# A change to a kernel

A Trainium2 kernel in Tile. Each change is traced through the code before it is run; then its result is given, and at the end why.

## The inputs

From the reference program:

~~~python
D_MODEL = 2048
BATCH = 1
SEQ = 256
DEPTH = 2
GRID_W = 64
N_MIXERS = 2
HEAD_DIM = 128
A_HEADS = 16
A_KV_HEADS = 4
ROPE_THETA = 10000.0
A_Q_BLOCK = 128
A_QKV_WIDTH = (A_HEADS + 2 * A_KV_HEADS) * HEAD_DIM
B_GROUPS = ((128, 1), (512, 4), (2048, 16))
B_HEADS_PER_GROUP = 8
B_Q_BLOCK = 64
B_WIDTH = len(B_GROUPS) * B_HEADS_PER_GROUP * HEAD_DIM
B_QKV_WIDTH = 3 * B_WIDTH
REL_BUCKETS = 32
REL_MAX_DISTANCE = 1024
D_FF = 5632
CONV_WIDTH = 3
EPS = 1e-6
NEG_INF = -1e30
N_A_LAYERS = (DEPTH + 1) // 2
N_B_LAYERS = DEPTH // 2
kernel_name = "hybrid_axial_gqa_dilated_convffn_encoder"
_drawn_inputs = setup_inputs
def setup_inputs(seed: int = 0) -> dict:
    key = jax.random.key(seed)
    ks = jax.random.split(key, 16)
    f32 = jnp.float32
    nrm = lambda k, shape, sc: jax.random.normal(k, shape, f32) * sc
    return {
        "x": jax.random.normal(ks[0], (BATCH, SEQ, D_MODEL), f32),
        "a_w_qkv": nrm(ks[1], (N_A_LAYERS, D_MODEL, A_QKV_WIDTH), D_MODEL ** -0.5),
        "a_w_o": nrm(ks[2], (N_A_LAYERS, A_HEADS * HEAD_DIM, D_MODEL), (A_HEADS * HEAD_DIM) ** -0.5),
        "a_q_gain": 1.0 + nrm(ks[3], (N_A_LAYERS, HEAD_DIM), 0.02),
        "a_k_gain": 1.0 + nrm(ks[4], (N_A_LAYERS, HEAD_DIM), 0.02),
        "b_w_qkv": nrm(ks[5], (N_B_LAYERS, D_MODEL, B_QKV_WIDTH), D_MODEL ** -0.5),
        "b_w_o": nrm(ks[6], (N_B_LAYERS, B_WIDTH, D_MODEL), B_WIDTH ** -0.5),
        "rel_bias": nrm(ks[7], (REL_BUCKETS, len(B_GROUPS) * B_HEADS_PER_GROUP), 0.5),
        "mix_norm": 1.0 + nrm(ks[8], (DEPTH, D_MODEL), 0.02),
        "ffn_norm": 1.0 + nrm(ks[9], (DEPTH, D_MODEL), 0.02),
        "w_up": nrm(ks[10], (DEPTH, D_MODEL, 2 * D_FF), D_MODEL ** -0.5),
        "conv_w": nrm(ks[11], (DEPTH, CONV_WIDTH, 2 * D_FF), CONV_WIDTH ** -0.5),
        "conv_b": nrm(ks[12], (DEPTH, 2 * D_FF), 0.01),
        "w_down": nrm(ks[13], (DEPTH, D_FF, D_MODEL), D_FF ** -0.5),
        "final_norm": 1.0 + nrm(ks[14], (D_MODEL,), 0.02),
    }
def setup_inputs(seed=0):
    import zlib
    import numpy as np
    out = dict(_drawn_inputs(seed))
    spreads = {}
    factors = {'a_q_gain': 8.0,
     'a_k_gain': 8.0,
     'mix_norm': 8.0,
     'conv_b': 5.507,
     'final_norm': 21.625,
     'ffn_norm': 4.929,
     'rel_bias': 3.565}
    for name, (base, spread) in spreads.items():
        noise = np.random.default_rng([zlib.crc32(name.encode()), seed]).standard_normal(out[name].shape)
        drawn = base * np.exp(spread * noise) if base else spread * noise
        out[name] = __import__('jax').numpy.asarray(drawn.astype(out[name].dtype))
    for name, factor in factors.items():
        out[name] = (out[name] * factor).astype(out[name].dtype)
    return out
~~~

## The kernel

This version passes the check below. Parts that the changes do not touch are left out, as marked.

~~~python
from contextlib import ExitStack
from functools import partial
import concourse.bass as bass
import concourse.tile as tile
from concourse import mybir
from concourse._compat import with_exitstack
F32 = mybir.dt.float32
F32R = mybir.dt.float32r
AF = mybir.ActivationFunctionType
ALU = mybir.AluOpType
AX = mybir.AxisListType
P = 128
D = 2048
NT = 256
NKT = D // P
EPS = 1e-6
NPAIR = 11
NROW = 32 * NPAIR
HALVES = ((0, 6), (6, 11))
SCALE = 128.0 ** -0.5
NRAW, NHL = 4, 4
AHEAD = 60
UP = 2, 4, 6, 8
MIX = (0, 1), (0, 2), (1, 1), (1, 2)
MIX_ORDER = (1, 0), (2, 0), (3, 0), (1, 1), (2, 1), (0, None), (3, 1)
EVEN = range(0, 16, 2)
UP_ORDER = (1, 0), (2, 0), (3, 0), (0, None), (1, 1), (2, 1), (3, 1)
NWARM = 11
QC = [(q, c) for q in range(4) for c in range(4)]
BY_POOL, BY_ACT, BY_DVE = QC[:7], QC[7:13], QC[13:]
@with_exitstack
def tile_encoder(ctx: ExitStack, tc: tile.TileContext, x, xT, w_a, w_ao, q_gain, k_gain, w_b, w_bo,
                 rel_bias, gains, w_up, conv, w_down, final_norm, rope, ident_c, onehot, out):
    nc = tc.nc
    PS = bass.MemoryType.PSUM
    cpool = ctx.enter_context(tc.tile_pool(name="cpool", bufs=1))
    hpool = ctx.enter_context(tc.tile_pool(name="hpool", bufs=1))
    spool = ctx.enter_context(tc.tile_pool(name="spool", bufs=1))
    small = ctx.enter_context(tc.tile_pool(name="small", bufs=2))
    accp = ctx.enter_context(tc.tile_pool(name="accp", bufs=4, space=PS))
    psp = ctx.enter_context(tc.tile_pool(name="psp", bufs=4, space=PS))
    dpool = ctx.enter_context(tc.tile_pool(name="dpool", bufs=1, space=bass.MemoryType.DRAM))
    ident = cpool.tile([P, P], F32, name="ident")
    gain = cpool.tile([P, 4, NKT], F32, name="gain")
    nhalf = cpool.tile([P, 8], F32, name="nhalf")
    act0 = cpool.tile([P, 8], F32, name="act0")
    nc.gpsimd.memset(nhalf, -0.5)
    nc.scalar.dma_start(gain, gains)
    nc.scalar.activation(act0, nhalf, AF.Copy)
    nc.gpsimd.dma_start(ident, ident_c)
    h = hpool.tile([P, 2, D], F32, name="h")
    small.tile([P, 8], F32, name="space", bufs=1)
    uid = [0]
    def nm(s):
        uid[0] += 1
        return f"{s}_{uid[0]}"
    def ps_tile():
        return psp.tile([P, 512], F32, tag="ps", name=nm("ps"))
    turn = [0]
    def copy(o, i):
        turn[0] ^= 1
        if turn[0]:
            nc.scalar.activation(o, i, AF.Copy)
        else:
            nc.vector.tensor_copy(o, i)
    pending, spare, beside = [], [], []
    def start(gen):
        if next(gen, StopIteration) is not StopIteration:
            pending.append(gen)
    def step(mid=False):
        if mid:
            beside[:] = [g for g in beside if next(g, StopIteration) is not StopIteration]
            return
        while pending:
            if next(pending[0], StopIteration) is not StopIteration:
                return
            pending.pop(0)
        if spare and next(spare[0], StopIteration) is StopIteration:
            spare.pop(0)
    def drain(keep=0):
        while len(pending) > keep or beside:
            step(True)
            if len(pending) > keep:
                step()
    extra, count = [None], [0]
    def raw_tile():
        count[0] += 1
        if extra[0] and count[0] % 3 == 0:
            pool, tags = extra[0]
            tags.append(tags.pop(0))
            return pool.tile([P, 2, 512], F32, tag=tags[0], name=nm("raw"), bufs=2 if len(tags) == 1 else 1)
        return spool.tile([P, 2, 512], F32, tag="raw", name=nm("raw"), bufs=NRAW)
    newest, evac = [None], [None]
    def of_m(x, m):
        return x[m] if isinstance(x, tuple) else x[:, m * P:(m + 1) * P]
    def feed(accs, lhs, kg, wap, first, last, by_m=False, pieces=1, mid=None, begun=()):
        raws, w = [], 2048 // pieces
        for i in range(max(pieces, 2)):
            if pieces < 4 or i % 2 == 0:
                raws.append(raw_tile())
            w = min(w, 1024)
            r = raws[-1].rearrange("p a c -> p (a c)")
            k = i % 2 if pieces == 4 else 0
# ... lines 104 to 106 left out
        def mms(order):
            for m, kt in order:
                (wh, wl), j = hls[kt // 2], kt % 2
                xh, xl = lhs[4 * kg + kt][:2]
                st, sp = first and kt == 0 and m not in begun, last and kt == 3
                xh, xl = of_m(xh, m), of_m(xl, m)
                nc.tensor.matmul(accs[m], xh, wh[:, j, :], start=st, stop=False)
                nc.tensor.matmul(accs[m], xh, wl[:, j, :], start=False, stop=False)
                nc.tensor.matmul(accs[m], xl, wh[:, j, :], start=False, stop=sp)
        hls = []
        for s in range(2):
            wh = spool.tile([P, 2, 512], F32R, tag="wh", name=nm("wh"), bufs=NHL)
            wl = spool.tile([P, 2, 512], F32R, tag="wl", name=nm("wl"), bufs=NHL)
# ... lines 120 to 132 left out
    def new_acc():
        return [accp.tile([P, 512], F32, tag="acc", name=nm("acc")) for _ in range(2)]
    def project(w, n, lhs, kgs, by_m=False):
        accs = new_acc()
        for i, kg in enumerate(kgs):
            end = i == len(kgs) - 1
            feed(accs, lhs, kg, w[n, kg], i == 0, end, by_m and end)
        return accs
    def fast_unit(acc, pick, wap0, wap1, begun, end, spot):
        def load(wap, i):
            r = raw_tile()
            nc.sync.dma_start(r.rearrange("p a c -> p (a c)"), wap[:, i * 1024:(i + 1) * 1024])
            return r
# ... lines 146 to 148 left out
        for i, (q, r) in enumerate(((1, b11), (2, b21), (3, b22), (5, t1), (7, b12), (6, t2), (4, t4))):
            wh = spool.tile([P, 2, 512], F32R, tag="wh", name=nm("wh"), bufs=NHL)
            wl = spool.tile([P, 2, 512], F32R, tag="wl", name=nm("wl"), bufs=NHL)
# ... lines 152 to 157 left out
            for j in range(2):
                st = q not in begun and j == 0
                sp = q in end and j == 1
                a, b = (x[j] if isinstance(x, tuple) else x[:, j] for x in (xh, xl))
                nc.tensor.matmul(acc[q], a, wh[:, j], start=st, stop=False)
                nc.tensor.matmul(acc[q], a, wl[:, j], start=False, stop=False)
                nc.tensor.matmul(acc[q], b, wh[:, j], start=False, stop=sp)
            begun.add(q)
            if spot is not None:
                step(i % 2 == 0)
    def fold(acc, n0, n1, one, two):
        def hs(m, n):
            return h[:, m, n * 512:(n + 1) * 512]
# ... lines 171 to 185 left out
    def pair(wd, ns, lhs, order, spot, folds, post, hurry=0, ready=None):
        (a2, a4), (a3, a8) = new_acc(), new_acc()
        acc, begun = {2: a2, 3: a3, 4: a4, 8: a8}, set()
        sides = [a2, a4], [a3, a8]
        fasts = [kg for kg, side in order if side is None]
        added = []
        def finish(side):
            add_residual(sides[side], ns[side])
            added.append(side)
        def closing():
            yield from fold(acc, *ns, *folds())
            for side in range(2 if post else 0):
                yield
                while side not in added:
                    yield
                post(ns[side])
        for i, (kg, side) in enumerate(order):
            while ready is not None and kg not in ready:
                step()
            if side is None:
                if kg == fasts[0]:
                    while beside:
                        step(True)
                    while ready is not None and "u" not in ready:
                        step()
                    acc.update({q: ps_tile() for q in (1, 5, 6, 7)})
                later = {s for _, s in order[i + 1:]}
                end = [q for q, s in ((1, None), (5, None), (6, None), (7, None), (2, 0), (4, 0), (3, 1))
                       if not later & {None, s}]
                fast_unit(acc, lhs[-1 - kg], wd[ns[0], kg], wd[ns[1], kg], begun, end, spot)
                if kg == fasts[-1]:
                    beside.append(closing())
                    if 0 not in later:
                        finish(0)
                continue
            mine = ((2, 4), (3, 8))[side]
            end = not any(s in (side, None) for _, s in order[i + 1:])
            feed(sides[side], lhs, kg, wd[ns[side], kg], not begun.issuperset(mine), end,
                 begun=[m for m in range(2) if mine[m] in begun])
            begun.update(mine)
# ... lines 226 to 230 left out
    def project_last(w, n, lhs, kgs, first_done, last_done):
# ... lines 232 to 235 left out
        for kg in kgs[-2:]:
            hls = []
            for i in range(2):
                raw = raw_tile()
                wh, wl = (spool.tile([P, 2, 512], F32R, tag=t, name=nm(t), bufs=NHL) for t in ("wh", "wl"))
# ... lines 241 to 246 left out
        def mms(o, m, cols, kg, hls, first, last):
            for kt in range(4):
                (wh, wl), j = hls[kt // 2], kt % 2
                xh, xl = lhs[4 * kg + kt][:2]
                xh, xl = of_m(xh, m), of_m(xl, m)
                nc.tensor.matmul(o, xh, wh[:, j, cols], start=first and kt == 0, stop=False)
                nc.tensor.matmul(o, xh, wl[:, j, cols], start=False, stop=False)
                nc.tensor.matmul(o, xl, wh[:, j, cols], start=False, stop=last and kt == 3)
# ... lines 255 to 282 left out
    def split_in_order(hi, lo, src):
        tc.keep_in_program_order(nc.scalar.activation(hi, src, AF.Copy))
        tc.keep_in_program_order(nc.vector.tensor_tensor(lo, src, hi.bitcast(F32), ALU.subtract))
    def split(hi, lo, src):
        if lo is None:
            copy(hi, src)
            return
        nc.scalar.activation(hi, src, AF.Copy)
        nc.vector.tensor_tensor(lo, src, hi.bitcast(F32), ALU.subtract)
    def split_scaled(hi, lo, src, sc):
        nc.scalar.activation(hi, src, AF.Copy, scale=sc)
        if lo is None:
            return
        nc.vector.scalar_tensor_tensor(lo, src, sc, hi.bitcast(F32), ALU.mult, ALU.subtract)
    def mm3(o, lhsT, rhs, ls, rs, start, stop):
        (lh, ll), (rh, rl) = lhsT, rhs
        if ll is None:
            nc.tensor.matmul(o, lh[ls], rh[rs], start=start, stop=stop)
            return
        nc.tensor.matmul(o, lh[ls], rh[rs], start=start, stop=False)
        nc.tensor.matmul(o, lh[ls], rl[rs], start=False, stop=False)
        nc.tensor.matmul(o, ll[ls], rh[rs], start=False, stop=stop)
    def pair_tile(pool, shape, tag, bufs=1, whole=False):
        if whole:
            return pool.tile(shape, F32, tag=tag + "h", name=nm(tag), bufs=bufs), None
        return tuple(pool.tile(shape, F32R, tag=tag + c, name=nm(tag + c), bufs=bufs) for c in "hl")
    def new_hT(kt):
        t = hpool.tile([P, 2 * NT], F32R, tag=f"x{kt}", name=nm("xh"))
        return t[:, :NT], t[:, NT:], t
    def pair_slot(kt, shape, dt=F32, name="pr"):
        return hpool.tile(shape, dt, tag=f"a{kt // 2}", name=nm(name))
    def new_slots(kts):
        slots = {}
        for kt in kts[::2]:
            t = slots["t", kt] = pair_slot(kt, [P, 4, NT], F32R, "a")
            for j in range(2):
                slots[kt + j] = t[:, 2 * j], t[:, 2 * j + 1]
        return slots
    def sumsq_cols(ss, n, junk):
        for m in range(2):
            nc.scalar.activation(junk(), h[:, m, n * 512:(n + 1) * 512], AF.Square,
                                 accum_out=ss[:, m, n:n + 1])
    def quad_tile(pool, tag, bufs=1):
        return pool.tile([P, 4, 8, 32], F32, tag=tag, name=nm("quad"), bufs=bufs)
    def wide_tile(pool, tag, bufs=1):
        return pool.tile([P, 8, P], F32, tag=tag, name=nm("wide"), bufs=bufs)
    def quad_T(quad, at, src):
        nc.vector.transpose(quad[:, :, at, :], src.rearrange("p (x c t) -> p c x t", c=4, t=32))
    def quad_move(o, quad, qcs=QC):
        for q, c in qcs:
            nc.gpsimd.tensor_copy(o[32 * c:32 * c + 32, :, 32 * q:32 * q + 32],
                                  quad[32 * q:32 * q + 32, c])
    def block_T(o, s, b, g):
        rows, cols = slice(32 * g, 32 * g + 32), slice(32 * b, 32 * b + 32)
        nc.vector.transpose(o[cols].rearrange("p a (m t) -> p a m t", m=2)[:, :, :, rows],
                            s[rows].rearrange("p m (a c) -> p a m c", c=P)[:, :, :, cols])
    next_space = [None]
    def quad_place(o, quad, which, pool):
        for i in which:
            q, c = QC[i]
            dst, src = o[32 * c:32 * c + 32, :, 32 * q:32 * q + 32], quad[32 * q:32 * q + 32, c]
            if i in pool:
                nc.gpsimd.tensor_copy(dst, src)
            else:
                nc.scalar.activation(dst, src, AF.Copy)
    def late_transpose(hT, n, g, pool, tag, new_quad):
        def put(kt, src):
            hT[kt] = new_hT(kt)
            split_scaled(*hT[kt][:2], src, gain[:, g, kt:kt + 1])
# ... lines 352 to 384 left out
    def rsqrt_mean(dst, ss, n, eps=EPS):
        w = ss.shape[-1]
        ms = small.tile([P, w], F32, tag="ms", name=nm("ms"))
        nc.vector.tensor_scalar(ms, ss, 1.0 / n, eps, op0=ALU.mult, op1=ALU.add)
        nc.gpsimd.tensor_tensor(dst, ms, nhalf[:, :w], ALU.pow)
    warm = spool.tile([P, 2, 512], F32R, tag="wl", name="warm", bufs=NHL)
    nc.vector.memset(warm[:, 0, :].bitcast(F32), 0.0)
    wps = ps_tile()
    for _ in range(NWARM):
        nc.tensor.matmul(wps, warm[:, 0, :P], warm[:, 0, :], start=True, stop=True)
    def finish_rstd(ss):
        tot = small.tile([P, 2], F32, tag="tot", name=nm("tot"))
        nc.vector.tensor_reduce(tot, ss, axis=AX.X, op=ALU.add)
        rstd = small.tile([P, 2], F32, tag="rstd", name=nm("rstd"))
        rsqrt_mean(rstd, tot, D)
        return rstd
    def add_residual(accs, n):
        for m in range(2):
            hs = h[:, m, n * 512:(n + 1) * 512]
            nc.vector.tensor_tensor(hs, accs[m], hs, ALU.add)
    def new_ss():
        return small.tile([P, 2, 4], F32, tag="ss", name=nm("ss"))
    def junk_of(pool):
        return lambda: pool.tile([P, 512], F32, tag="junk", name=nm("junk"))
    def load_taps(l):
        cr = spool.tile([P, 3, P], F32, tag="cr", name=nm("cr"), bufs=1)
        cw = spool.tile([P, NROW], F32, tag="cw", name=nm("cw"), bufs=1)
        rows = conv[l].rearrange("b o (r c) -> (b o r) c", c=P)
        nc.gpsimd.dma_start(cr[:, 0:2, :], rows[0:2 * P].rearrange("(a p) c -> p a c", p=P))
        nc.gpsimd.dma_start(cr[:NROW - 2 * P, 2, :], rows[2 * P:NROW])
        def turn():
            yield
            t = ps_tile()
            for a in range(3):
                w = min(P, NROW - a * P)
                nc.tensor.transpose(t[:, a * P:a * P + w], cr[:w, a, :], ident[:w, :w])
            nc.vector.tensor_copy(cw, t[:, :NROW])
        return cw, turn()
    def evac_scaled(pool, accs, rstd, bufs=2):
        o = pool.tile([P, 2, 512], F32, tag="stg", name=nm("stg"), bufs=bufs)
        for m in range(2):
            evac[0] = nc.scalar.activation(o[:, m, :], accs[m], AF.Copy, scale=rstd[:, m:m + 1])
        return o
    def sums_begun(lhs, kg, r, st, wait=0):
        for _ in range(wait):
# ... lines 430 to 443 left out
    def sums_made(lhs, kg, at, st, picks):
        own = [pair_slot(at + 2 * i, [P, 4, 2, P], F32R, "s") for i in range(2)]
        split_in_order(*own, st.rearrange("p i (j t) -> p i j t", j=2))
        pick = {q: tuple(tuple(lhs[4 * kg + b + j][i][:, m * P:(m + 1) * P] for j in range(2)) for i in range(2))
                for q, b, m in ((1, 0, 0), (2, 2, 0), (4, 2, 1))}
        for q, i in ((5, 0), (6, 1), (7, 2), (3, 3)):
            pick[q] = own[0][:, i], own[1][:, i]
        picks[kg] = pick
    def sums(lhs, kg, at, r, st, picks):
        yield from sums_begun(lhs, kg, r, st)
        sums_made(lhs, kg, at, st, picks)
    def up_pair(w, ns, lhs, order, picks, junk, fold_tile, first_done):
        (a2, a4), (a3, a8) = new_acc(), new_acc()
        acc, begun = {2: a2, 3: a3, 4: a4, 8: a8}, set()
        sides = (a2, a4), (a3, a8)
        tt = nc.vector.tensor_tensor
        for i, (kg, side) in enumerate(order):
            later = {s for _, s in order[i + 1:]}
            if side is None:
                acc.update({q: ps_tile() for q in (1, 5, 6, 7)})
                end = [q for q, s in ((1, None), (5, None), (6, None), (7, None), (2, 0), (4, 0), (3, 1))
                       if not later & {None, s}]
                fast_unit(acc, picks[kg], w[ns[0], kg], w[ns[1], kg], begun, end, None)
            else:
                mine = ((2, 4), (3, 8))[side]
                feed(sides[side], lhs, kg, w[ns[side], kg], not begun.issuperset(mine),
                     not later & {side, None}, begun=[m for m in range(2) if mine[m] in begun])
                begun.update(mine)
            if 0 in begun or not begun >= {1, 2} or later & {0, None}:
                continue
            begun.add(0)
            a, t = junk(), fold_tile()
            v, w_ = t[:, 0], t[:, 1]
# ... lines 477 to 488 left out
    def ffn(l, hT, ss_in, cw, g_next, last, side=None):
        with tc.tile_pool(name=nm("fpool"), bufs=1) as fp:
            junk = junk_of(fp)
            next_space[0] = fp, ("quad", 2), ("cv", 1)
            quad_tile(fp, "quad", 2)
            wide_tile(fp, "cv")
            fp.tile([P, 6, 2, P], F32R, tag="sx", name=nm("sx"), bufs=2)
            drain(1)
            step()
            rstd = finish_rstd(ss_in)
            part = small.tile([P, 2], F32, tag="part", name=nm("part"), bufs=1)
            hTn, ss = {}, new_ss()
            fins = []
            def fin(c0, c1):
                return fins[c0 // 512][:, c0 % 512:(c1 - 1) % 512 + 1]
            def load_fin():
                for n in range(4):
                    fins.append(hpool.tile([P, 512], F32, tag=f"x{n}", name=nm("fin")))
                    nc.gpsimd.dma_start(fins[n], final_norm[n * 512:(n + 1) * 512].partition_broadcast(P))
            def tap(n, j, i):
                k = 16 * n + 4 * (0, 2, 1, 3)[i] + j
                return cw[:, k:k + 1]
            def u_tile(i):
                return fp.tile([P, 4 * 2 * 129], F32, tag=f"u{i}", name=nm("u"))
            us = []
            def spot(i):
                return u_tile(i)[:, :1024].rearrange("p (a c) -> p a c", a=2)
            def folds():
                return [fp.tile([P, 2, 512], F32, tag=t, name=nm("fold")) for t in ("stg", "st")]
            def st_tile():
                return fp.tile([P, 2, 512], F32, tag="st", name=nm("fold"))
            def new_us():
                us[:] = [u_tile(i).rearrange("p (j m t) -> p j m t", j=4, m=2) for i in range(3)]
                for u in us:
                    nc.gpsimd.memset(u[:, :, 0, P:], 0.0)
            def halves(v):
                return v.rearrange("p (m t) -> p m t", m=2)
            def conv(blk):
                n, u, c = blk
                for j in range(4):
                    tc.keep_in_program_order(nc.scalar.activation(
                        halves(c[:, j]), u[:, j, :, :P], AF.Identity, bias=tap(n, j, 3), scale=tap(n, j, 1)))
                    if j == 1:
                        yield
                flat = u.rearrange("p j m t -> p j (m t)")
                for j in range(4):
                    cj = halves(c[:, j])
                    for i, o in ((0, 0), (2, 1)):
                        nc.vector.scalar_tensor_tensor(cj, halves(flat[:, j, o:o + NT])[:, ::-1], tap(n, j, i), cj,
                                                       ALU.mult, ALU.add)
                    if j == 1:
                        yield
            def turned(s, u, at_once=False):
                quad = quad_tile(fp, "quad", 2)
                for m in range(2):
                    quad_T(quad, slice(m, 8, 2), s[:, m])
                def move(i, put):
                    q, c = QC[i]
                    put(u[32 * c:32 * c + 32, :, :, 32 * q:32 * q + 32],
                        quad[32 * q:32 * q + 32, c].rearrange("p (j m) t -> p j m t", m=2))
                for i in range(0, 16, 2):
                    move(i, nc.gpsimd.tensor_copy)
                if not at_once:
                    yield
                for i in range(1, 16, 2):
                    move(i, partial(nc.scalar.activation, func=AF.Copy))
            def gate_gen(accs, blk, value):
                s = evac_scaled(fp, accs, rstd, 1)
                yield
                yield from turned(s, blk[1])
                if value is not None:
                    for _ in range(1 if blk[0] not in UP else 4 if value[5] // 4 - 1 in fast else 3):
                        yield
                    with tc.issue_after(evac[0].ins):
                        nc.scalar.activation(value[3], value[3], AF.Silu)
                    yield from product(value)
            def product(value):
                n, u, cv, cg, _, _ = value
                yield from conv((n, u, cv))
                nc.vector.tensor_tensor(cv, cg, cv, ALU.mult)
            def value_gen(accs, blk, gate, last):
                s = evac_scaled(fp, accs, rstd, 1)
                yield
                if gate[0] + 1 in (p for _, p in HALVES):
                    yield from turned(s, blk[1], True)
                    yield
                    yield from conv(gate)
                    nc.scalar.activation(gate[2], gate[2], AF.Silu)
                    yield
                    yield from act_split(last)
                    return
                yield from turned(s, blk[1])
                wait = 5 if last is None or gate[0] + 1 in UP else 4 if gate[0] in UP else 2
                if gate[0] + 1 in UP and last is not None and last[5] // 4 in fast:
                    for _ in range(wait):
                        yield
                    wait = 1
                if last is not None:
                    for _ in act_split(last):
                        yield
                        wait -= 1
                    wait -= 1
                for _ in range(max(wait, 1)):
                    yield
                yield from conv(gate)
            def act_split(value):
                slots, k0 = value[4:]
                cv = value[2]
                if k0 // 4 in fast:
                    slots[-1 - k0 // 4], *parts = combined(cv, k0)
                    if hf == 1:
                        plain_too(k0, 20 + 2 * fast.index(k0 // 4), *parts)
                    ready.add(k0 // 4)
                    yield
                    return
                slots.update(new_slots(range(k0, k0 + 4)))
                for j in range(4):
                    hi, lo = slots[k0 + j]
                    tc.keep_in_program_order(nc.scalar.activation(hi, cv[:, j, :], AF.Copy))
                    nc.vector.tensor_tensor(lo, cv[:, j, :], hi.bitcast(F32), ALU.subtract)
                    if j == 1:
                        yield
                ready.add(k0 // 4)
            def combined(cv, k0):
                v = cv.rearrange("p (b j) (m t) -> p b j m t", b=2, m=2)
                st = fp.tile([P, 4, 2, P], F32, tag="quad", name=nm("st"), bufs=2)
                a11, a21, a12, a22 = v[:, 0, :, 0], v[:, 0, :, 1], v[:, 1, :, 0], v[:, 1, :, 1]
# ... lines 616 to 618 left out
                sx = fp.tile([P, 6, 2, P], F32R, tag="sx", name=nm("sx"), bufs=2)
# ... lines 620 to 627 left out
            def plain_too(k0, spot, v, sx):
                c = pair_slot(spot, [P, 2, 2, P], F32R, "c")
                split_in_order(c[:, 0], c[:, 1], v[:, 0, :, 1])
                for kt in range(4):
                    b, j = divmod(kt, 2)
                    one = (sx[:, 4, j], sx[:, 5, j]) if b else (c[:, 0, j], c[:, 1, j])
                    slots[k0 + kt] = (sx[:, b, j], one[0]), (sx[:, 2 + b, j], one[1])
            def flush(value):
                yield
                yield from product(value)
                ready.add("u")
                yield
                yield
                yield from act_split(value)
            def next_u():
                us.append(us.pop(0))
                return us[0]
# ... lines 645 to 647 left out
            for hf, (p0, p1) in enumerate(HALVES):
# ... lines 649 to 653 left out
                for p in range(p0, p1):
                    k0 = 4 * (p - p0)
                    cg = fp.tile([P, 4, NT], F32, tag="cg", name=nm("cg"))
                    cv = fp.tile([P, 4, NT], F32, tag="cv", name=nm("cv"))
                    gate, value = (p, next_u(), cg), (NPAIR + p, next_u(), cv, cg, slots, k0)
                    def gate_done(accs, gate=gate, last_value=last_value):
                        gen = gate_gen(accs, gate, last_value)
                        if gate[0] in UP:
                            next(gen)
                            beside.append(gen)
                        else:
                            start(gen)
                    first = partial(sums, hT, 0, 16, cg, cv, picks)
                    if p == p0 and hf == 1:
                        sums_made(hT, 0, 16, early[1], picks)
                    if p == 0:
# ... lines 670 to 672 left out
                    else:
                        gate_done(project(w_up[l], p, hT, kgs))
                        va = project(w_up[l], NPAIR + p, hT, kgs)
                    extra[0] = fp, ["raw2"]
                    start(value_gen(va, value, gate, last_value))
                    last_value = value
                    if p == 1 and side is not None:
                        spare.append(side())
                start(flush(last_value))
                def post(n):
                    if hf == 1 and last:
                        for m in range(2):
                            hs = h[:, m, n * 512:(n + 1) * 512]
                            nc.scalar.activation(junk(), hs, AF.Square, accum_out=ss[:, m, n:n + 1])
                            nc.gpsimd.tensor_tensor(hs, hs, fin(n * 512, (n + 1) * 512), ALU.mult)
                        if n == 2:
                            nc.vector.tensor_reduce(part, ss[:, :, :3], axis=AX.X, op=ALU.add)
                            nc.vector.tensor_scalar(part, part, 1.0 / D, EPS, op0=ALU.mult, op1=ALU.add)
                    elif hf == 1:
                        sumsq_cols(ss, n, junk)
                        start(late_transpose(hTn, n, g_next, fp, "cg", lambda: quad_tile(fp, "quad", 2)))
                def done(accs, n):
                    add_residual(accs, n)
                    post(n)
                def square_into(hs, sc):
                    nc.vector.scalar_tensor_tensor(junk()[:, :hs.shape[-1]], hs, 1.0, hs, ALU.mult, ALU.mult,
                                                   accum_out=sc)
                def root(sc, base):
                    ms = small.tile([P, 1], F32, tag="ms", name=nm("ms"))
                    nc.vector.tensor_scalar(ms, sc, 1.0 / D, base, op0=ALU.mult, op1=ALU.add)
                    r = small.tile([P, 1], F32, tag="rstd", name=nm("rstd"))
                    nc.gpsimd.tensor_tensor(r, ms, nhalf[:, :1], ALU.pow)
                    return r
                outv = out.rearrange("(p m) c -> m p c", m=2)
                def put(m, c0, c1, how, r):
                    hs = h[:, m, c0:c1]
                    if how == "fin":
                        nc.vector.scalar_tensor_tensor(hs, hs, r, fin(c0, c1), ALU.mult, ALU.mult)
                    elif how == "act":
                        nc.scalar.activation(hs, hs, AF.Copy, scale=r)
                    else:
                        nc.vector.tensor_scalar(hs, hs, r, None, op0=ALU.mult)
                def send(m, c0, c1, eng):
                    eng.dma_start(outv[m, :, c0:c1], h[:, m, c0:c1])
                def first_out(acc):
                    hs = h[:, 0, 1536:]
                    nc.vector.tensor_tensor(hs, acc, hs, ALU.add)
                    square_into(hs, ss[:, 0, 3:4])
                    r = root(ss[:, 0, 3:4], part[:, 0:1])
                    put(0, 1536, 2048, "fin", r)
                    put(0, 0, 1024, "act", r)
                    put(0, 1024, 1536, "act", r)
                    send(0, 0, 1024, nc.sync)
                    send(0, 1024, 2048, nc.sync)
                def last_out(acc, parts):
                    hs = h[:, 1, 1536:]
                    nc.vector.tensor_tensor(hs, acc, hs, ALU.add)
                    s2 = small.tile([P, 2], F32, tag="s2", name=nm("s2"), bufs=1)
# ... lines 731 to 733 left out
                    base = small.tile([P, 1], F32, tag="base", name=nm("base"), bufs=1)
# ... lines 735 to 754 left out
                if hf == 0:
                    for ns in (0, 1), (2, 3):
                        if ns[0] == 2:
                            early = [fp.tile([P, 4, NT], F32, tag=t, name=nm(t)) for t in ("cg", "cv")]
# ... lines 759 to 784 left out
        return hTn, ss
    def out_proj(w, slots, kgs, late, g_next, junk, pool, tag, new_quad, cuts=(), units=None):
        hTn, ss = {}, new_ss()
        def post(n):
            sumsq_cols(ss, n, junk)
            start(late_transpose(hTn, n, g_next, pool, tag, new_quad))
        def done(accs, n):
            add_residual(accs, n)
            post(n)
# ... lines 794 to 809 left out
    def recombined(kg, slots, own, tmp):
# ... lines 811 to 829 left out
        slots[-1 - kg] = pick
    def evac_split(pool, accs, rstd, whole=None):
        hi, lo = pair_tile(pool, [P, 2, 512], "v") if whole is None else (whole, None)
        for m in range(2):
            split_scaled(hi[:, m, :], lo if lo is None else lo[:, m, :], accs[m], rstd[:, m:m + 1])
        return hi, lo
# ... lines 836 to 848 left out
    def heads_T_dve(o, s, pool, tag):
        hi, lo = o
        t = hi if lo is None else pool.tile([P, 4, NT], F32, tag=tag, name=nm("tT"))
        for b in range(4):
            if b:
                yield
            for g in range(4):
                block_T(t, s, b, g)
        if lo is not None:
            split(hi, lo, t)
    def mixer_a():
        with tc.tile_pool(name="apool", bufs=1) as ap:
# ... lines 861 to 863 left out
            rp = ap.tile([P, 2, 2, P], F32, tag="pTh", name="rp", bufs=4)
            gbs = ap.tile([P, 4, P], F32, tag="pTl", name="gbs", bufs=4)
            tabs = {}
            rstd = []
            def tables():
                nc.sync.dma_start(rp, rope)
                for i, (nme, g) in enumerate((("k", k_gain), ("q", q_gain))):
                    gb = gbs[:, i, :]
                    nc.sync.dma_start(gb, g.partition_broadcast(P))
                    ct = ap.tile([P, 2, P], F32, name="ct_" + nme)
                    st = ap.tile([P, 2, P], F32, name="st_" + nme)
# ... lines 875 to 882 left out
            def load_xT(n):
                xt = ap.tile([P, 4, NT], F32, tag=("qTh", "qTl", "vh", "vl")[n], name=nm("xt"))
                def load(j0, j1):
                    nc.sync.dma_start(xt[:, j0:j1, :], xT[:, 4 * n + j0:4 * n + j1, :])
                def prep(j):
                    kt = 4 * n + j
                    hT[kt] = new_hT(kt)
                    split_scaled(*hT[kt][:2], xt[:, j, :], gain[:, 0, kt:kt + 1])
# ... lines 891 to 896 left out
                def mid(i):
                    if i < 3:
                        load(i + 1, i + 2)
                    prep(i)
                return mid
            def load_x(n):
                nc.sync.dma_start(h[:, :, n * 512:(n + 1) * 512],
                                  x[:, n * 512:(n + 1) * 512].rearrange("(p m) c -> p m c", m=2))
                sumsq_cols(ss_in, n, junk)
# ... lines 906 to 919 left out
            def qk_post(accs, which, keep, scale=1.0, spread=False):
                s = evac_scaled(ap, accs, rstd[0], 1)
                ct, st = tabs[which]
                ssq = small.tile([P, 8], F32, tag="ssq", name=nm("ssq"))
                r = small.tile([P, 8], F32, tag="rqk", name=nm("rqk"), bufs=3)
                ro = ap.tile([P, 2, 512], F32, tag="ro", name=nm("ro"))
                t2 = ap.tile([P, 2, 512], F32, tag="t2", name=nm("t2"))
# ... lines 927 to 952 left out
            def k_gen(accs):
                keep = []
                yield from qk_post(accs, "k", keep)
                ro, rk = keep
                yield
                for m in range(2):
                    kv = ro[:, m, :].rearrange("p (a c) -> p a c", a=4)
                    nc.vector.tensor_tensor(kv, kv, rk[:, 4 * m:4 * m + 4, None].to_broadcast([P, 4, P]),
                                            ALU.mult)
                yield
                yield from heads_T_dve(kT, ro, ap, "t2")
# ... lines 964 to 967 left out
            def attend(g, accs):
                keep = []
                yield from qk_post(accs, "q", keep, SCALE, g > 0)
                ro, rq = keep
                rqv = rq.rearrange("p (m a) -> p m a", m=2)
                qT = pair_tile(ap, [P, 4, NT], "qT")
                yield
                beside.append(weigh(g, ro, rq, rqv, qT))
            def weigh(g, ro, rq, rqv, qT):
# ... lines 977 to 979 left out
                for i in range(4):
# ... lines 981 to 985 left out
                    mx = small.tile([P, 2], F32, tag="mx", name=nm("mx"), bufs=3)
# ... lines 987 to 992 left out
                    l = small.tile([P, 2], F32, tag="l", name=nm("l"), bufs=3)
# ... lines 994 to 1023 left out
            def new_pT():
                return pair_tile(ap, [P, 4, P], "pT", 4)
            def turn_pair(i, prs):
                quad = pair_slot(16 + i, [P, 4, 8, 32], name="quad")
                for j in range(2):
                    yield
                    quad_T(quad, slice(4 * j, 4 * j + 4), prs[j].rearrange("p m c -> p (m c)"))
                return quad
            def by_transfer(g, i, prs):
                quad = yield from turn_pair(i, prs)
                there = dpool.tile([P, 4, 256], F32, tag="there", name=nm("there"), bufs=3)
# ... lines 1035 to 1046 left out
                def pTs():
                    for j in range(2):
                        pT = new_pT()
                        split_in_order(*(t.rearrange("p x (q t) -> p q x t", q=4) for t in pT),
                                       o[:, :, 4 * j:4 * j + 4, :])
                        yield pT
                yield from times_v(g, i, pTs())
            def by_copies(g, i, prs):
                quad = yield from turn_pair(i, prs)
                o = pair_slot(20 + i, [P, 8, P], name="wide")
                quad_move(o, quad)
                for _ in range(3):
                    yield
                def pTs():
                    for j in range(2):
                        pT = new_pT()
                        split_in_order(*pT, o[:, 4 * j:4 * j + 4])
                        yield pT
                yield from times_v(g, i, pTs())
            def by_identity(g, i, prs):
                def pTs():
                    for j in range(2):
                        t = ps_tile().rearrange("p (x c) -> p x c", c=P)
                        for m in range(2):
                            for kt in range(2):
                                nc.tensor.transpose(t[:, 2 * m + kt, :], prs[j][:, m, kt * P:(kt + 1) * P], ident)
                        pT = new_pT()
                        split(*pT, t)
                        yield pT
# ... lines 1076 to 1082 left out
    scr = dpool.tile([24, 1024], F32, name="scr")
    def bias_lines():
        oc, oh, ln = (pair_slot(kt, [P, 1024], dt, t) for kt, t, dt in ((22, "oc", F32), (20, "oh", F32R), (14, "ln", F32)))
        nc.gpsimd.dma_start(oc, onehot)
        rb = small.tile([P, 24], F32, name="rb", bufs=1)
# ... lines 1088 to 1091 left out
        rh, rl = (small.tile([P, 24], F32R, name=t, bufs=1) for t in ("rh", "rl"))
# ... lines 1093 to 1103 left out
    def mixer_b(hT, ss_in):
        with tc.tile_pool(name="bpool", bufs=1) as bp:
# ... lines 1106 to 1112 left out
            btg = bp.tile([P, 2, 4, P], F32, tag="btg", name="btg")
            def lines(first, start, n=4):
                return bass.AP(tensor=scr.tensor, offset=scr.offset + first * 1024 + start - (P - 1),
                               ap=[[1, P], [1024, n], [1, P]])
            def biases(hf, g):
                if g == 0:
                    bt0 = [bp.tile([P, 2, 2, NT], F32, tag=f"e{n}", name=nm("bt0")) for n in range(2)]
# ... lines 1120 to 1131 left out
            def tmp():
                return bp.tile([P, 4, NT], F32, tag="pT", name=nm("tmp"), bufs=2)
            def fold_tile():
                return bp.tile([P, 2, 512], F32, tag="vh", name=nm("fold"))
            cw, turn = load_taps(1)
            allp = slice(None)
            for hf in range(2):
                nmx = small.tile([P, 3, 8], F32, tag="nmx", name=nm("nmx"))
                lsum = small.tile([P, 3, 8], F32, tag="lsum", name=nm("lsum"))
                nmv = nmx.rearrange("p g (m a) -> p g m a", m=2)
                probs = []
                e = small.tile([P, 3, 8], F32, tag="e", name=nm("e"))
                def heads(o, s):
                    hi, lo = o
                    t = hi if lo is None else bp.tile([P, 4, NT], F32, tag="vl", name=nm("tT"))
# ... lines 1147 to 1158 left out
                def k_gen(accs, kT):
                    ks = evac_scaled(bp, accs, rstd)
                    yield
                    yield from heads(kT, ks)
                def s_gen(g, accs, kT, bts, nmx=nmx, lsum=lsum, nmv=nmv, probs=probs, e=e):
# ... lines 1164 to 1169 left out
                    W = NT if g == 0 else P
                    for i in range(4):
# ... lines 1172 to 1177 left out
                        lg = bp.tile([P, 2, NT], F32, tag="lg", name=nm("lg"), bufs=2)
# ... lines 1179 to 1199 left out
                    mn = small.tile([P, 8], F32, tag="mn", name=nm("mn"))
# ... lines 1201 to 1210 left out
                def value_stage(hf=hf, probs=probs, e=e, vs=vs):
# ... lines 1212 to 1226 left out
                    def place(quad, n):
                        o = wide_tile(bp, ("kTh", "kTl", "qTh", "qTl")[n])
                        if hf == 1 and n > 1:
                            quad_place(o, quad, range(16), EVEN)
                        else:
                            quad_move(o, quad)
                        if n < 2:
                            for i in range(2):
                                turned[0, 2 * n + i] = o[:, 4 * i:4 * i + 4].rearrange("p x c -> p (x c)")
                        else:
                            for i in range(4):
                                turned[n - 1, i] = o[:, 2 * i:2 * i + 2].rearrange("p x c -> p (x c)")
                    def new_quad():
                        return quad_tile(bp, "stg", 2)
                    def round_head(i):
                        both = bp.tile([P, 2, 2 * NT], F32R, tag="pT", name=nm("pT"), bufs=2)
                        pTs[i] = hi, lo = both[:, 0], both[:, 1]
                        src = turned.pop((0, i))
                        tc.keep_in_program_order(nc.scalar.activation(hi, src, AF.Copy))
                        nc.vector.tensor_tensor(lo, src, hi.bitcast(F32), ALU.subtract)
# ... lines 1247 to 1298 left out
                        def k_done(accs, g=g, kTs=kTs):
                            kTs.append(pair_tile(bp, [P, 4, NT], "kT", 1, g > 0))
                            gen = k_gen(accs, kTs[0])
                            next(gen)
                            beside.append(gen)
# ... lines 1304 to 1316 left out
                v12 = [bp.tile([P, 2, 512], F32, tag=f"e{n}", name=nm("v12")) for n in range(2)]
# ... lines 1318 to 1322 left out
            def own(kg):
                return pair_tile(bp, [P, 4, NT], "qT" if kg else "kT")
            def spot(i):
                t = ("vh", 1) if i == 0 else ("pT", 2)
                return bp.tile([P, 2, 512], F32, tag=t[0], name=nm("sum"), bufs=t[1])
            def folds():
                return [bp.tile([P, 2, 512], F32, tag=t, name=nm("fold")) for t in ("btg", "vh")]
# ... lines 1330 to 1335 left out
def _bucket(rel):
    import numpy as np
    nb, exact = 16, 8
    n = np.abs(rel)
    nf = np.maximum(n, 1).astype(np.float32)
    big = exact + (np.log(nf / np.float32(exact)) / np.float32(np.log(1024 / exact))
                   * np.float32(nb - exact)).astype(np.int32)
    big = np.minimum(big, nb - 1)
    return np.where(rel > 0, nb, 0) + np.where(n < exact, n, big)
# ... lines 1345 to 1364 left out
    return rope, np.eye(P, dtype=np.float32), oh
def _pack(w):
    k, n = w.shape
    return w.reshape(k // 512, 4, P, n // 512, 512).transpose(3, 0, 2, 1, 4).reshape(n // 512, k // 512, P, 2048)
def kernel(**inputs):
# ... lines 1370 to 1377 left out
    conv = np.concatenate([a["conv_w"], a["conv_b"][:, None, :]], axis=1)
    conv = conv[:, [0, 2, 1, 3]].reshape(2, 4, 2 * NPAIR, 512).transpose(0, 2, 1, 3).reshape(2, 2 * NPAIR, 1, 2048)
# ... lines 1380 to 1400 left out
    for name, v in ins:
        v = np.ascontiguousarray(v)
        arrays[f"in_{name}_dram"] = v
        args.append(nc.dram_tensor(f"in_{name}_dram", v.shape, mybir.dt.from_np(v.dtype), kind="ExternalInput").ap())
    args.append(nc.dram_tensor("out_0_dram", (NT, D), F32, kind="ExternalOutput").ap())
# ... lines 1406 to 1410 left out
~~~

## The check

Each version is built for the chip and then run in the instruction-level simulator with its race detector on. The run must end, and the outputs must be finite and agree with the reference within bounds. A version can fail by a data race, a semaphore race, a deadlock, NaN or inf, wrong values, a read of memory that it has not written, or a refusal by the build. The simulator fills memory that was never written with NaN and refuses most reads of bytes that still belong to an earlier tile. Tile gives a tile its slot at its first write; tiles of one tag take their slots in the order in which the code first writes them, while other ready work may be reordered; a deadlock over slots is found when the kernel is built. The race detector takes semaphore waits and drains, with what follows from them, as order. Queue order serves between TensorE's matmuls and transposes, except in the row-tile case below; on another engine it does not order a compute instruction's write after an earlier compute instruction's read, whatever the distance. It also counts as data races, when nothing orders them, two engines on one PSUM bank and 32-partition quadrant, reads included; two matmuls from different row tiles of one tiling mode into one bank and quadrant; and two Pool instructions in which different Q7 cores both read or both write the same 16 partitions, the cores being counted from each operand's start partition. A wait on an engine's compute instruction covers its earlier compute instructions. Most reads of SBUF or PSUM bytes last written under another tensor's name are refused, padding included.

## Change 1, to the kernel above

~~~diff
--- before.py
+++ after.py
@@ -85,10 +85,10 @@
     extra, count = [None], [0]
     def raw_tile():
         count[0] += 1
-        if extra[0] and count[0] % 3 == 0:
+        if extra[0] and count[0] % (3 if len(extra[0][1]) > 1 else 5) == 0:
             pool, tags = extra[0]
             tags.append(tags.pop(0))
-            return pool.tile([P, 2, 512], F32, tag=tags[0], name=nm("raw"), bufs=2 if len(tags) == 1 else 1)
+            return pool.tile([P, 2, 512], F32, tag=tags[0], name=nm("raw"))
         return spool.tile([P, 2, 512], F32, tag="raw", name=nm("raw"), bufs=NRAW)
     newest, evac = [None], [None]
     def of_m(x, m):
@@ -538,6 +538,29 @@
                                                        ALU.mult, ALU.add)
                     if j == 1:
                         yield
+            def flat_of(u):
+                return u.rearrange("p j m t -> p j (m t)")
+            def conv_begun(blk):
+                n, u, c = blk
+                t = fp.tile([P, 4, NT], F32, tag="side", name=nm("side"))
+                flat = flat_of(u)
+                for j in range(4):
+                    tc.keep_in_program_order(nc.scalar.activation(
+                        halves(c[:, j]), u[:, j, :, :P], AF.Identity, bias=tap(n, j, 3), scale=tap(n, j, 1)))
+                    nc.gpsimd.tensor_scalar(halves(t[:, j]), halves(flat[:, j, :NT])[:, ::-1], tap(n, j, 0), None,
+                                            op0=ALU.mult)
+                    if j == 1:
+                        yield
+                nc.gpsimd.dma_start(c.rearrange("p j t -> p (j t)"), t.rearrange("p j t -> p (j t)"),
+                                    accum_op=ALU.add)
+                yield
+                for j in range(4):
+                    nc.gpsimd.tensor_scalar(u[:, j], u[:, j], tap(n, j, 2), None, op0=ALU.mult)
+            def conv_ended(blk):
+                n, u, c = blk
+                side = flat_of(u)[:, :, 1:NT + 1].rearrange("p j (m t) -> p j m t", m=2)[:, :, ::-1]
+                cv = c.rearrange("p j (m t) -> p j m t", m=2)
+                nc.vector.tensor_tensor(cv, cv, side, ALU.add)
             def turned(s, u, at_once=False):
                 quad = quad_tile(fp, "quad", 2)
                 for m in range(2):
@@ -561,12 +584,18 @@
                         yield
                     with tc.issue_after(evac[0].ins):
                         nc.scalar.activation(value[3], value[3], AF.Silu)
-                    yield from product(value)
-            def product(value):
+                    yield from product(value, True)
+                if blk[0] + 1 not in (p for _, p in HALVES):
+                    yield from conv_begun(blk)
+            def product(value, begun=False):
                 n, u, cv, cg, _, _ = value
-                yield from conv((n, u, cv))
+                if begun:
+                    conv_ended((n, u, cv))
+                else:
+                    yield from conv((n, u, cv))
                 nc.vector.tensor_tensor(cv, cg, cv, ALU.mult)
             def value_gen(accs, blk, gate, last):
+                blk = blk[:3]
                 s = evac_scaled(fp, accs, rstd, 1)
                 yield
                 if gate[0] + 1 in (p for _, p in HALVES):
@@ -590,7 +619,8 @@
                     wait -= 1
                 for _ in range(max(wait, 1)):
                     yield
-                yield from conv(gate)
+                conv_ended(gate)
+                yield from conv_begun(blk)
             def act_split(value):
                 slots, k0 = value[4:]
                 cv = value[2]
~~~

### Trace

1. The diff, hunk by hunk.
- `raw_tile`: with one extra tag the diversion period goes from 3 to 5; the `bufs=` argument is dropped, so tag `raw2` in `fp` takes the pool's `bufs=1` instead of 2.
- New `flat_of`, `conv_begun`, `conv_ended`: new tag `side` in `fp`, [128, 4, 256] fp32; Pool `tensor_scalar` with pointer scalars from `cw`; an accumulating SBUF-to-SBUF DMA into `c`; in-place scaling of `u`; one DVE add.
- `gate_gen`/`product`: `product(value, True)` uses `conv_ended`; `conv_begun(blk)` follows unless p+1 is 6 or 11.
- `value_gen`: `blk = blk[:3]`; the final `conv(gate)` becomes `conv_ended(gate)` then `conv_begun(blk)`.

2. Space and `raw2`. Two slots of 2·512·4 = 4096 B become one, and `side` adds 4·256·4 = 4096 B. Net growth in `fp` is zero. Can one slot deadlock? Two `raw2` tiles are five `raw_tile` calls apart. The one printed holder of several raws, the list in `fast_unit`, names seven tiles, and the lines that load them are left out, so this stays unjudged. For multi-tag lists the period and `bufs=1` are unchanged.

3. Arithmetic. The old `conv` forms c = tap1·u + tap3, then adds tap0·flat[0:256] and tap2·flat[1:257], each with the halves swapped. In the new code ACT writes the same first term. Pool writes t = tap0·swapped flat[0:256], and the DMA adds t to c. Pool then scales `u[:, j]`, all 258 columns, by tap2, and `conv_ended` adds swapped flat[1:257]. The pad at `u[:, :, 0, P:]` is 0 and stays 0·tap = 0. `turned` rewrites columns 0..127 of both halves at each reuse, so scaling does not compound. The sum matches, provided begun precedes ended.

4. Unwritten bytes. `u[:, j]` has shape [128, 2, 129] and includes `u[:, j, 1, 128]`, flat index 257. `new_us` runs `memset(u[:, :, 0, P:], 0.0)`, which is m = 0 only. `turned` writes `32 * q:32 * q + 32`, up to column 127. The old `conv` read flat up to index 256, which is m = 1, column 127. No printed line but the new in-place scaling writes flat index 257 under the name `u`. The new line `nc.gpsimd.tensor_scalar(u[:, j], u[:, j], tap(n, j, 2), ...)` reads it on all 128 partitions for j = 0..3. On the first use in `ffn(0)` those bytes are either never written or left by a tile of the closed `apool`. Lines 645 to 647, which follow `next_u`, are left out. Three such lines would have had no cause to fill a column nothing read. This is a read of foreign or unwritten bytes when `conv_begun` first executes, for gate p = 0.

5. Which blocks are begun. p = 0..4 and 6..9: the gate is begun in `gate_gen`, ended in `value_gen`; the value is begun in `value_gen`, ended in the next `gate_gen` by `product(value, True)`. p = 5 and 10: the gate skips `conv_begun` and `value_gen` takes the `conv(gate)` branch; `flush` calls `product(value)` with the full `conv`. For p = 5 the last value is p = 4, begun earlier. The pairing holds for every p.

6. Silu in `gate_gen`. `value[3]` is `cg` of the previous pair, finished by `conv_ended(gate)` if `value_gen(p-1)` was traced first. `product` then needs `conv_begun(value p-1)` fully traced, including the scaling loop after its second `yield`. For gates not in `UP`, `start(gen)` puts the generator on `pending` behind `value_gen(p-1)`, and `step` runs `pending[0]` to its end first. That closes p = 1, 3, 5, 7, 9, 10 as far as printed. For p in `UP` (2, 4, 6, 8) the gate is on `beside` and runs by `step(True)` independently of `pending`. The old `conv(gate)` had two yields with DVE work after the second; the new tail also has two yields, with `conv_ended(gate)` before the first and the scaling after the second. So the end of `value_gen(p-1)` sits at the same step as before, and Silu already had to follow it.

7. Gate tail against `value_gen(p)`. `gate_gen(p)` now has the two yields of `conv_begun` at its end, except for p = 5 and 10. For p off `UP` both lie on `pending` in order. For p in `UP` with an earlier value the gate needs 1 + 1 + 3 or 4 + 2 advances on `beside`; `product` lost two yields and `conv_begun` adds two, so its length is unchanged. `value_gen(p)` reaches `conv_ended(gate)` after at least six pending steps. The step calls in `feed` are left out; a misorder there could give wrong values, and cannot be shown.

8. Slots of `cg` and `cv`, each `bufs=1`. `cg(p)` is first written in `conv_begun` inside `gate_gen(p)`, directly after `tensor_tensor(cv, cg, cv)` reads `cg(p-1)` for the last time. The release precedes the write. `cv(p)` is first written in `conv_begun(blk)` at the end of `value_gen(p)`, after `act_split(last)` has read `cv(p-1)`. That order holds too. `first = partial(sums, hT, 0, 16, cg, cv, picks)` uses the same tiles as scratch earlier in lines left out; Tile orders those as write-after-read. For p in `UP`, `gate_done` is called only when `first_done` fires, after the fast unit at position 3 of `UP_ORDER`; the remainder is not printed. Tag `side` is written by Pool and read by the DMA in the same generator, so each tile is releasable before the next.

9. Ring of `u`. Three tiles: gate p, value p, gate p+1. Value p+1 reuses the tile of gate p, ended in `value_gen(p)`. Gate p+2 reuses that of value p, ended in `gate_gen(p+1)`. The last read of each is traced no later than before.

10. Legality. All Pool operands are SBUF and start at partition 0. The Trainium skill (DMA: Bandwidth & Descriptors) allows accumulation during a DMA from the GpSimd queue only, which is the queue used, and warns that other accesses to those bytes must wait on its semaphore; Tile supplies that wait for the ACT write before and the DVE add after. Rows are 4096 contiguous bytes, one writer per element. Whether Pool accepts a pointer scalar with a negative-step input, the Trainium skill does not say.

11. Pool neighbours. The scaling follows the eight `move` copies, whose operands start at partitions 32q and 32c. Same-tile accesses to `u` get Tile's waits. Counted from start partitions, a full-width read of `u` and a 32-partition read of `quad` could involve different cores on the same 16 partitions. A possible race, not a shown one.

12. Weighing. The certain fault is step 4: the in-place scaling reads column 128 of half 1, which nothing writes under that tile's name, on the first gate block of layer 0. `conv_ended` does not read the scaled value, so NaN should not reach the output; the refusal of the read is the expected stop. A build deadlock from `raw2` or a build refusal would come earlier but is not shown. The forecast is a read of unwritten or foreign memory.

Verdict before the run: it reads memory that it has not written, or goes out of bounds (chance of passing: 10 in 100).

### Result

The version read memory that it had not written, or went out of bounds.

~~~text
RuntimeError: Attempt to read data for sbuf tensor u_547_2636 (id: 489) accessed memory that's potentially conflicting with
  - qTl_366_1728 (line 308, id: 333)
~~~

## Trying a fix

Step 4 found it: the full-width scaling reads `u_547_2636` (id 489) at flat index 257, never written. Those bytes still belong to `qTl_366_1728` (line 308, id 333), a `pair_tile` of `mixer_a`. The scaling must cover only indices 1 to 256, which `conv_ended` reads.

~~~diff
--- before.py
+++ after.py
@@ -556,5 +556,6 @@
                 yield
                 for j in range(4):
-                    nc.gpsimd.tensor_scalar(u[:, j], u[:, j], tap(n, j, 2), None, op0=ALU.mult)
+                    nc.gpsimd.tensor_scalar(flat[:, j, 1:NT + 1], flat[:, j, 1:NT + 1], tap(n, j, 2), None,
+                                            op0=ALU.mult)
             def conv_ended(blk):
                 n, u, c = blk
~~~

Flat indices 1 to 256 hold `turned` columns and the zero pad at 128, all written, and they are exactly what `conv_ended` adds, so the refusal should go. No space is added. The build had already passed, which clears slot deadlock. Left are the begun-before-ended order on `beside`, and full-width Pool writes to `u` after 32-partition moves by other Q7 cores, which could be a race the first stop hid. Chance of passing: 66 in 100.

The patched version passed the check.

The pass confirms that the column-257 read was what stopped the run, and that no further fault lay behind it for the check. On a chip the patched version was not run. It is a cure: the stray read is gone, while the Pool scaling and everything `conv_ended` adds remain, so nothing is given up. Clearing column 128 of half 1 in `new_us` would also supply the missing write. That lines 645 to 647 write nothing there was a guess.

## Why change 1 failed

The check's rule decides: most reads of bytes last written under another tensor's name are refused, padding included, and this one is. Before the change, `conv` read at most `flat[:, j, 1:257]`, ending at index 256, so the unwritten column did no harm. By the code only the checker objects: the access stays inside `u`, the operation is elementwise, and neither `conv` nor `conv_ended` reads the scaled column afterwards (chip: not run).

The trace in hindsight. Step 4 decided it, and its guess about the left-out lines after `next_u` held.

Step 2 is false in "The one printed holder of several raws": `feed` also keeps a list, `raws`, of at least two. Step 7 miscounts in "after at least six pending steps": for p in `UP` with an earlier value, the yields before `conv_ended(gate)` are one, one in `turned`, one in `act_split` and two of the wait, and `start` already takes the first, so the fifth step reaches it. Step 8 is too general: for p = 5 and 10 `conv_begun` is skipped, so `cg(p)` is first written by `conv(gate)` in `value_gen` and `cv(p)` by the full `conv` in `flush`. None of these slips bears on the fault.

Steps 2, 7 and 8 rested on left-out lines; steps 10 and 11 left Pool legality and a Pool race open. The patched version differs from the failing one in a single statement, so `raw2` at one slot, the generator order and the Pool operands clear the check; that settles nothing about the chip.

To carry over. When a change adds an in-place or whole-slice operation on a padded tile, compare the index range it reads with the union of ranges written under that tile's name; a memset of one half's pad column leaves the other half's unwritten.
